# A change to a kernel

A Trainium2 kernel in raw Bass. Each change is traced through the code before it is run; then its result is given, and at the end why.

## The inputs

From the reference program:

~~~python
D_MODEL = 1024
BATCH = 1
SEQ = 512
DEPTH = 1
GRID_W = 64
CTX_LEN = 256
D_CONV = 512
CONV_W = 3
D_RWKV = 512
HEAD_SIZE = 64
N_RWKV_HEADS = D_RWKV // HEAD_SIZE
D_MIX = D_CONV + D_RWKV
D_DECAY_LORA = 64
D_AAA_LORA = 64
D_GATE_LORA = 128
COL_SIZES = (D_CONV, D_CONV, D_CONV, D_RWKV, D_RWKV, D_RWKV, D_GATE_LORA, D_DECAY_LORA, D_DECAY_LORA, D_AAA_LORA, D_AAA_LORA)
COL_SPLITS = (512, 1024, 1536, 2048, 2560, 3072, 3200, 3264, 3328, 3392)
D_IN_PROJ = 3 * D_CONV + 3 * D_RWKV + D_GATE_LORA + 2 * D_DECAY_LORA + 2 * D_AAA_LORA
N_KEYS = 128
N_EXPERTS = N_KEYS * N_KEYS
PEER_HEADS = 8
PEER_TOPK = 16
D_QUERY = 256
D_HALF = D_QUERY // 2
PEER_CHUNK = 128
NORM_EPS = 1e-6
LNX_EPS = 64e-5
kernel_name = 'hybrid_conv_rwkv7_peer_dit_layer'
_drawn_inputs = setup_inputs
def setup_inputs(seed: int = 0) -> dict:
    key = jax.random.key(seed)
    ks = jax.random.split(key, 25)
    L, D = DEPTH, D_MODEL
    def nrm(k, shape, s):
        return jax.random.normal(k, shape, jnp.float32) * s
    return {
        'x': nrm(ks[0], (BATCH, SEQ, D), 1.0),
        'c': nrm(ks[1], (BATCH, D), 1.0),
        'ctx': nrm(ks[2], (BATCH, CTX_LEN, D), 1.0),
        'c_ctx': nrm(ks[3], (D,), 1.0),
        'w_mod': nrm(ks[4], (L, D, 6 * D), 0.5 * D ** -0.5),
        'b_mod': nrm(ks[5], (L, 6 * D), 0.01),
        'norm_gains': 1.0 + nrm(ks[6], (L, 4, D), 0.05),
        'w_in': nrm(ks[7], (L, D, D_IN_PROJ), D ** -0.5),
        'w_out': nrm(ks[8], (L, D_MIX, D), D_MIX ** -0.5),
        'conv_w': nrm(ks[9], (L, CONV_W, D_CONV), CONV_W ** -0.5),
        'tshift_mu': jax.random.uniform(ks[10], (L, 2, 3, D_RWKV), jnp.float32, 0.0, 0.5),
        'decay_w0': jax.random.uniform(ks[11], (L, 2, D_RWKV), jnp.float32, -6.0, 0.0),
        'decay_w2': nrm(ks[12], (L, 2, D_DECAY_LORA, D_RWKV), 0.5 * D_DECAY_LORA ** -0.5),
        'iclr_a0': nrm(ks[13], (L, 2, D_RWKV), 0.5),
        'iclr_a2': nrm(ks[14], (L, 2, D_AAA_LORA, D_RWKV), 0.5 * D_AAA_LORA ** -0.5),
        'gate_w2': nrm(ks[15], (L, D_GATE_LORA, D_RWKV), D_GATE_LORA ** -0.5),
        'k_k': 0.85 + nrm(ks[16], (L, D_RWKV), 0.05),
        'k_a': 1.0 + nrm(ks[17], (L, D_RWKV), 0.05),
        'r_k': nrm(ks[18], (L, N_RWKV_HEADS, HEAD_SIZE), 0.1),
        'lnx_g': 1.0 + nrm(ks[19], (L, D_RWKV), 0.05),
        'lnx_b': nrm(ks[20], (L, D_RWKV), 0.01),
        'peer_wq': nrm(ks[21], (L, D, PEER_HEADS * D_QUERY), D ** -0.5),
        'peer_subkeys': nrm(ks[22], (L, PEER_HEADS, 2, N_KEYS, D_HALF), D_HALF ** -0.5),
        'peer_u': nrm(ks[23], (L, N_EXPERTS, D), D ** -0.5),
        'peer_v': nrm(ks[24], (L, N_EXPERTS, D), D ** -0.5),
    }
def setup_inputs(seed=0):
    import zlib
    import numpy as np
    out = dict(_drawn_inputs(seed))
    spreads = {}
    factors = {'lnx_b': 5.396}
    for name, (base, spread) in spreads.items():
        noise = np.random.default_rng([zlib.crc32(name.encode()), seed]).standard_normal(out[name].shape)
        drawn = base * np.exp(spread * noise) if base else spread * noise
        out[name] = __import__('jax').numpy.asarray(drawn.astype(out[name].dtype))
    for name, factor in factors.items():
        out[name] = (out[name] * factor).astype(out[name].dtype)
    return out
~~~

## The kernel

This version passes the check below. Parts that the changes do not touch are left out, as marked.

~~~python
import concourse.bass as bass
from concourse import mybir
from contextlib import ExitStack
F32 = mybir.dt.float32
U32 = mybir.dt.uint32
ALU = mybir.AluOpType
ACT = mybir.ActivationFunctionType
AX = mybir.AxisListType
P = 128
D = 1024
KT = D // P
T = 512
TC = 256
TT = T + TC
NT = T // P
NTC = TC // P
# ... lines 17 to 19 left out
C = 64
NCH = TT // C
NXC = T // C
NB = 4
MOD_SLABS = [(0, 256), (256, 512), (768, 512), (1280, 512), (1792, 256)]
# ... lines 25 to 27 left out
HEADS = 8
KEYS = 128
# ... lines 30 to 32 left out
NCAND = sum(m * w for _, m, w in ROWS)
# ... lines 34 to 41 left out
RING = 8
def layer(nc, x, c, ctx_in, c_ctx, w_mod, b_mod, norm_gains, w_in, w_out, conv_w, tshift_mu,
          decay_w0, decay_w2, iclr_a0, iclr_a2, gate_w2, k_k, k_a, r_k, lnx_g, lnx_b,
          peer_wq, peer_subkeys, peer_u, peer_v, out):
    with ExitStack() as stack:
        _layer(nc, stack, x, c, ctx_in, c_ctx, w_mod, b_mod, norm_gains, w_in, w_out, conv_w, tshift_mu,
               decay_w0, decay_w2, iclr_a0, iclr_a2, gate_w2, k_k, k_a, r_k, lnx_g, lnx_b,
               peer_wq, peer_subkeys, peer_u, peer_v, out)
def _layer(nc, stack, x, c, ctx_in, c_ctx, w_mod, b_mod, norm_gains, w_in, w_out, conv_w, tshift_mu,
           decay_w0, decay_w2, iclr_a0, iclr_a2, gate_w2, k_k, k_a, r_k, lnx_g, lnx_b,
           peer_wq, peer_subkeys, peer_u, peer_v, out):
# ... lines 53 to 59 stand in the diff
        def __call__(self, *shape):
            n = 1
            for s in shape:
                n *= s
            a = arena[:, self.at:self.at + n]
            self.at += n
            assert self.at <= self.end, (self.at, self.end)
            if len(shape) == 2:
                a = a.rearrange("p (a b) -> p a b", b=shape[1])
            elif len(shape) == 3:
                a = a.rearrange("p (a b c) -> p a b c", b=shape[1], c=shape[2])
            elif len(shape) == 4:
                a = a.rearrange("p (a b c d) -> p a b c d", b=shape[1], c=shape[2], d=shape[3])
            return a
    def sem(name):
        return stack.enter_context(nc.semaphore(name))
    keep = Cut(0)
    ident = keep(P)
    xn = keep(NT, D)
# ... lines 79 to 83 left out
    eps = keep(4)
    silu_col = keep(KT, 2)
    yconv = keep(PAIRS, T)
    bonus = keep(PAIRS, T)
    gate = keep(PAIRS, T)
    pc_all = keep(2 * PAIRS, NCH)
    KEEP_END = keep.at
    cut = Cut(KEEP_END)
    hT = cut(KT, TT)
    wring = cut(3, KT, P)
# ... lines 94 to 99 stand in the diff
    xs = cut(NTC + NT, D)
    pcolA = cut(P)
    cc = cut(2, KT)
    ccs = cut(2, KT)
    ssq = cut(8)
    rstd = cut(8)
    tab = cut(KT, 2)
    assert cut.at <= ARENA - 2048
    cut = Cut(s3)
    lo_w = cut(TT)
# ... lines 110 to 135 left out
    CONV_BANKS = [(0, 2, 3), (5, 6, 7)]
# ... lines 137 to 140 left out
    cut = Cut(KEEP_END)
# ... lines 142 to 163 left out
    assert cut.at <= MOD
    cut = Cut(ARENA - 2048)
# ... lines 166 to 171 left out
    cut = Cut(MOD, ARENA - 2048)
    wmr = cut(KT, 256)
    silb = cut(KT, P)
    rows = cut(4, D)
    g1row, sh2row, a2row, g2row = (rows[:, i, :] for i in range(4))
    cut = Cut(KEEP_END + 8192)
    H2N = cut(NT, D)
    SC = arena[:, KEEP_END:KEEP_END + (NT + 1) * 2048].rearrange("p (t h k) -> p t h k", h=2 * HEADS, k=KEYS)
    brow = arena[:, KEEP_END:KEEP_END + 7 * D]
    ysq = H2N.rearrange("p a b -> p (a b)")[:, 2048:4096].rearrange("p (a x v) -> p a x v", x=NXC, v=DH)
    assert cut.at == KEEP_END + 8192 + 4096
    h2T = cut(KT, T)
    YT = h2T.rearrange("p a b -> p (a b)").rearrange("p (i c) -> p i c", c=P)
    u_ring = cut(RING, D)
    v_ring = cut(RING, D)
    wo = u_ring
    wqA = v_ring.rearrange("p s (k n) -> p s k n", k=KT)
    square_dump5 = cut(D)
# ... lines 190 to 196 stand in the diff
    SCs = cut(2, 2, KEYS)
    scores_left = cut(2, KEYS)
    one_hot = cut(TOPK, NCAND)
    v16a = cut(TOPK)
    i16 = cut(2, TOPK)
    cand = cut(64)
    cand_left = cut(64)
    iot = cut(64)
    top = cut(TOPK)
    pos = cut(TOPK)
    idx = cut(4, TOPK)
    neg_largest = cut(2)
    prob = cut(TOPK)
    exp_sum = cut(2)
    softmax_w = cut(2, TOPK)
    acts = cut(2, TOPK)
# ... lines 213 to 219 stand in the diff
    expert_f32 = table_bank[:, 48:64]
    cand_number = table_bank[:, 64:128]
    v16 = [v16a, v16b]
    square_dump = gate.rearrange("p a b -> p (a b)")[:, 0:512]
    wq2 = yconv.rearrange("p a b -> p (a b)").rearrange("p (s k n) -> p s k n", s=2, k=KT)
    skn = gate.rearrange("p a b -> p (a b)").rearrange("p (s n) -> p s n", n=P)
    skT = bonus.rearrange("p a b -> p (a b)").rearrange("p (s n) -> p s n", n=P)
    qT = arena[:, KEEP_END + 2048:KEEP_END + 3072].rearrange("p (s n) -> p s n", n=T)
    qB = gate.rearrange("p a b -> p (a b)")[:, 1024:1024 + 6 * P].rearrange("p (s n) -> p s n", n=3 * P)
    def v3(a):
        return a.rearrange("p (i c) -> p i c", c=P)
    bk_dram = nc.dram_tensor("bk_scratch", [2 * PAIRS, P, NCH * P], F32, kind="Internal").ap()
    kr_dram = nc.dram_tensor("kr_scratch", [2 * PAIRS, P, NCH * P], F32, kind="Internal").ap()
    vs_dram = nc.dram_tensor("vs_scratch", [PAIRS, P, NCH * P], F32, kind="Internal").ap()
    tri_dram = nc.dram_tensor("tri_scratch", [2 * 2 * NB * TRI], F32, kind="Internal").ap()
    inv_dram = nc.dram_tensor("inv_scratch", [2, 2 * NB * 8, SUB * SUB], F32, kind="Internal").ap()
    cond_loaded = sem("cond_loaded")
    param_rows_loaded = sem("param_rows_loaded")
    latents_loaded = [sem(f"latents_loaded{i}") for i in range(NT)]
    context_loaded = [sem(f"context_loaded{i}") for i in range(NTC)]
    wmod_loaded = [sem(f"wmod_loaded{i}") for i in range(len(MOD_SLABS))]
    constants_made = sem("constants_made")
    silu_made = sem("silu_made")
# ... lines 243 to 248 stand in the diff
    rstd_made = sem("rstd_made")
    vector_steps = sem("vector_steps")
    normed_rows = sem("normed_rows")
    rows_transposed = sem("rows_transposed")
    hT_latent = sem("hT_latent_columns")
    hT_context = sem("hT_context_columns")
    win_loaded = [sem(f"win_loaded{i}") for i in range(3)]
    projections_made = sem("projections_made")
    projections_evacuated = sem("projections_evacuated")
    lora_loaded = sem("lora_loaded")
# ... lines 259 to 320 left out
    subkeys_moved = sem("subkeys_moved")
    queries_done = sem("queries")
    queries_moved = sem("queries_moved")
    scores_done = sem("scores")
    scores_moved = sem("scores_moved")
    late_queries = sem("late_queries")
    late_queries_moved = sem("late_queries_moved")
    late_scores_done = sem("late_scores")
    late_scores_moved = sem("late_scores_moved")
# ... lines 330 to 347 left out
    block = stack.enter_context(nc.Block())
    x_v = x[0].rearrange("(t p) d -> t p d", p=P)
    ctx_v = ctx_in[0].rearrange("(t p) d -> t p d", p=P)
    wmod_v = w_mod[0].rearrange("(p k) n -> p k n", k=KT)
# ... lines 352 to 362 left out
    FV = {"kv": 1, "ge": 2, "go": 3}
    BP = {"a0": 1, "z0": 2, "a1": 3, "t0": 4, "x1": 5, "q": 6}
    BS = {"x0": 1, "q": 2}
    BV = {"z": 1, "x": 2, "a0": 3, "z0": 4, "a1": 5, "x1": 6}
    NFP, NFS, NFV, NBP, NBS, NBV = (len(t) for t in (FP, FS, FV, BP, BS, BV))
    SUB_STEPS = 2 * (SUB - 2) + 2
    NBLK = 3 * PAIRS
    def bcast(m, rows, cols):
        w = cols.stop - cols.start
        return m[rows, cols].unsqueeze(1).broadcast_to([rows.stop - rows.start, NB, w])
# ... lines 373 to 378 stand in the diff
        for n in range(NBLK):
            p, b = n // 3, n % 3
            nxt = ((n + 1) // 3, (n + 1) % 3) if n + 1 < NBLK else None
            chain = ((n - 1) // 3, (n - 1) % 3) if n else None
            do(p, b, nxt, chain)
        tail()
    def sync4(sp):
        sp.wait_ge(stage3_vector_done, PAIRS + 2)
        def front_loads(p, b):
            n = 3 * p + b
# ... lines 389 to 434 left out
        def row_load(p, j):
            if p or j:
                sp.wait_ge(modulation_rows, 4 * p + j)
            at = p * D + 2 * D + 256 * j
            sp.dma_start(wmr, wmod_v[:, :, at:at + 256]).then_inc(wmod_row_weights, 16)
# ... lines 440 to 505 left out
    def pool4(pool):
# ... lines 507 to 515 left out
        nc.gpsimd.tensor_copy(silb, silu_col[:, :, 0:1].broadcast_to([P, KT, P])).then_inc(silu_spread, 1)
        S = slice(0, 8 * 2 * NB)
# ... lines 518 to 541 left out
    def scalar4(act):
        def copies(cp, cb, i, which):
            for d in range(2):
# ... lines 545 to 549 left out
                elif (cb, i) == (2, 3):
# ... lines 551 to 553 left out
                nc.scalar.activation(Yb[HIGH, xc, d, which, :], src[HIGH, 0:DH], ACT.Identity)
                nc.scalar.activation(Yb[LOW, xc, d, which, :], src[LOW, DH:P], ACT.Identity).then_inc([y_from_state, y_from_chunk][which][d], 1)
# ... lines 556 to 562 left out
        def mod_row(p, j):
            act.wait_ge(modulation_rows, 4 * p + j + 1)
            nc.scalar.activation(rows[:, p, 256 * j:256 * j + 256], C1[j % 2][:, P:P + 256], ACT.Identity).then_inc(modulation_rows_moved, 1)
        def front_copies(p, b):
            n = 3 * p + b
            for d in range(2):
# ... lines 569 to 571 left out
                nc.scalar.activation(BKTs[n % 2][:, d], v3(W1[d][:, :]), ACT.Identity).then_inc(front_scalar[d], 1)
# ... lines 573 to 576 left out
                nc.scalar.activation(v3(SV[:, b, d]), v3(W2[d][:, :]), ACT.Identity).then_inc(front_scalar[d], 1)
        def front_turned(p, b):
            n = 3 * p + b
            for d in range(1, -1, -1):
                act.wait_ge(front_products[d], NFP * n + FP["nT"])
                nc.scalar.activation(MBDs[n % 2][:, d], v3(W2[d][:, :]), ACT.Identity).then_inc(front_scalar[d], 1)
# ... lines 583 to 585 left out
        def do(p, b, nxt, chain):
# ... lines 587 to 599 left out
            for d in range(2):
                act.wait_ge(back_products[d], NBP * n + BP["t0"])
                nc.scalar.activation(XX[:, d], v3(W2[d][:, :]), ACT.Identity).then_inc(back_scalar[d], 1)
# ... lines 603 to 608 left out
            for d in range(2):
# ... lines 610 to 612 left out
                nc.scalar.activation(v3(QQ[:, b, d]), v3(W2[d][:, :]), ACT.Identity).then_inc(back_scalar[d], 1)
# ... lines 614 to 620 left out
    def vector4(dve):
        def split(cp, cb, i):
# ... lines 623 to 627 left out
            for d in range(2):
# ... lines 629 to 632 left out
                nc.vector.scalar_tensor_tensor(TMPS[:, d], v3(SV[:, cb, d])[:, ci], pc_all[:, 2 * cp + d, c:c + 1],
                                               v3(KVP[:, cb, d])[:, ci], ALU.mult, ALU.add).then_inc(state_decayed[d], 1)
        def advance(cp, cb, i):
# ... lines 636 to 638 left out
            for d in range(2):
                ci = ITEMS[d][i]
                c = NB * ORDER[d][cb] + ci
                dst = v3(SV[:, nb, d])[:, ITEMS[d][ni]]
# ... lines 643 to 656 left out
        def even_products(p, b):
            n = 3 * p + b
            BKT = BKTs[n % 2]
            for d in range(2):
                dve.wait_ge(front_products[d], NFP * n + FP["kv"])
                pc = pc_all[:, 2 * p + d, NB * ORDER[d][b]:NB * ORDER[d][b] + NB]
                nc.vector.tensor_tensor(v3(KVP[:, b, d]), v3(W1[d][:, :]), pc.unsqueeze(2).broadcast_to([P, NB, P]),
                                        ALU.mult).then_inc(front_vector[d], 1)
                g = v3(W2[d][:, :])
# ... lines 666 to 670 left out
                nc.vector.tensor_tensor(v3(LE[:, b, d])[HIGH], g[HIGH], bcast(msk_e[:, d], HIGH, ALL), ALU.mult).then_inc(front_vector[d], 1)
        def masked_odd(p, b):
            n = 3 * p + b
            BKT = BKTs[n % 2]
            for d in range(2):
                g = v3(W1[d][:, :])
                dve.wait_ge(front_products[d], NFP * n + FP["go"])
                nc.vector.tensor_tensor(v3(LO[:, b, d])[LOW], g[LOW], bcast(msk_o[:, d], LOW, ALL), ALU.mult)
# ... lines 679 to 681 left out
        def base(n, dst, w, name):
            for d in range(2):
                at = 2 * NB * (d if w == 0 else 1 - d) + NB * d
                src = base_rows[:, at:at + NB].unsqueeze(2).broadcast_to([P, NB, P // SUB, SUB])
# ... lines 686 to 692 left out
        def do(p, b, nxt, chain):
# ... lines 694 to 710 left out
            for d in range(2):
                dve.wait_ge(back_products[d], NBP * n + BP["a0"])
                nc.vector.tensor_tensor(AA[:, d], v3(W1[d][:, :]), bcast(lvl[:, d, 0], ALL, ALL), ALU.mult).then_inc(back_vector[d], 1)
            if chain:
                advance(*chain, 1)
            for d in range(2):
                dve.wait_ge(back_products[d], NBP * n + BP["z0"])
                nc.vector.tensor_tensor(ZZ[:, d], v3(W2[d][:, :]), ZZ[:, d], ALU.add).then_inc(back_vector[d], 1)
            if chain:
                split(*chain, 2)
            for d in range(2):
                dve.wait_ge(back_products[d], NBP * n + BP["a1"])
                nc.vector.tensor_tensor(AA[:, d], v3(W1[d][:, :]), bcast(lvl[:, d, 1], ALL, ALL), ALU.mult).then_inc(back_vector[d], 1)
            if chain:
                advance(*chain, 2)
            for d in range(2):
                dve.wait_ge(back_products[d], NBP * n + BP["x1"])
                nc.vector.tensor_tensor(XX[:, d], v3(W1[d][:, :]), XX[:, d], ALU.add).then_inc(back_vector[d], 1)
# ... lines 729 to 739 left out
    def tensor4(pe):
        def read_state(cp, cb, i):
            for d in range(2):
# ... lines 743 to 752 left out
                nc.tensor.matmul(C1[d][:, 0:DH], v3(LE[:, cb, d])[:, ci], v3(SV[:, cb, d])[:, ci, 0:DH], start=True, stop=True)
                nc.tensor.matmul(C1[d][:, DH:P], v3(LO[:, cb, d])[:, ci], v3(SV[:, cb, d])[:, ci, DH:P], start=True,
                                 stop=True).then_inc(state_read[d], 1)
        def apply_chunk(cp, cb, i):
            for d in range(2):
# ... lines 758 to 766 left out
                nc.tensor.matmul(C2[d][:, 0:P], v3(QQ[:, cb, d])[:, ci], RB[:, d], start=True, stop=True).then_inc(chunk_applied[d], 1)
        def mod_row(p, j):
# ... lines 769 to 780 left out
            for k in range(KT):
                m = nc.tensor.matmul(C1[j % 2][:, P:P + 256], silb[:, k, :], wmr[:, k, :], start=k == 0, stop=k == KT - 1)
# ... lines 783 to 787 left out
        def turn_inputs(p, b):
            n = 3 * p + b
            for d in range(2):
# ... lines 791 to 794 left out
                elif n:
                    pe.wait_ge(front_scalar[d], NFS * n)
                four(lambda i: nc.tensor.transpose(W1[d][:, P * i:P * i + P], BKs[:, d, i], ident), front_products[d])
                four(lambda i: nc.tensor.transpose(W2[d][:, P * i:P * i + P], VSs[:, d, i], ident), front_products[d])
        def key_values(p, b):
            n = 3 * p + b
            BKT = BKTs[n % 2]
            for d in range(2):
                pe.wait_ge(front_scalar[d], NFS * n + FS["vT"])
                four(lambda i: nc.tensor.matmul(W1[d][:, P * i:P * i + P], BKT[:, d, i], v3(SV[:, b, d])[:, i],
# ... lines 805 to 815 left out
        def turn_triangles(p, b):
            n = 3 * p + b
            for d in range(1, -1, -1):
                pe.wait_ge(front_vector[d], NFV * n + FV["go"])
                four(lambda i: nc.tensor.transpose(W2[d][:, P * i:P * i + P], NBD[:, d, i], ident), front_products[d])
# ... lines 821 to 825 left out
        def do(p, b, nxt, chain):
# ... lines 827 to 865 left out
            for d in range(2):
                four(lambda i: nc.tensor.transpose(W2[d][:, P * i:P * i + P], ZZ[:, d, i], ident), back_products[d])
# ... lines 868 to 882 left out
                four(lambda i: nc.tensor.matmul(W2[d][:, P * i:P * i + P], XX[:, d, i], BKT[:, d, i],
                                                start=True, stop=True), back_products[d])
            if chain:
                apply_chunk(*chain, 3)
        def tail():
            for i in range(NB):
                read_state(PAIRS - 1, 2, i)
                apply_chunk(PAIRS - 1, 2, i)
        steps4(front, do, tail)
    wout_v = w_out[0].rearrange("(k p) n -> p k n", p=P)
# ... lines 893 to 898 stand in the diff
            sp.dma_start(wo[:, 4 * i:4 * i + 4], wout_v[:, 4 * i:4 * i + 4]).then_inc(wout_loaded[i], 16)
        sp.dma_start(brow[:, 0:4 * D], b_mod[0, 2 * D:6 * D].unsqueeze(0).broadcast_to([P, 4 * D])).then_inc(rows_loaded, 16)
        sp.dma_start(brow[:, 4 * D:7 * D], norm_gains[0, 1:4].rearrange("g d -> (g d)").unsqueeze(0)
                     .broadcast_to([P, 3 * D])).then_inc(rows_loaded, 16)
        for i in range(8):
            sp.dma_start(wqA[:, i], wq_v[:, :, P * i:P * i + P]).then_inc(wq_half_loaded[i // 4], 16)
        sp.wait_ge(y_gated, 2 * PAIRS)
        sp.dma_start(skn, skey_v).then_inc(subkeys_loaded, 16)
        for i in range(8, HS):
            if i % 4 == 0:
                sp.wait_ge(queries_done, i // 4 - 1)
            sp.dma_start(wqA[:, i % 8], wq_v[:, :, P * i:P * i + P]).then_inc(wq_half_loaded[i // 4 % 2], 16)
        sp.wait_ge(mixer_output, NT)
        for i in range(HS):
            if i >= 2:
                sp.wait_ge(late_queries, i - 1)
            sp.dma_start(wq2[:, i % 2], wq_v[:, :, P * i:P * i + P]).then_inc(wq_loaded[i % 2], 16)
# ... lines 916 to 918 left out
    def scalar5(act):
# ... lines 920 to 924 left out
        for p in range(PAIRS):
            for b in range(2):
                act.wait_ge(y_transposed, 2 * p + b + 1)
                bank = v3(psum[4 + (2 * p + b) % 4][:, :])
                for rows, cols in ((LOW, slice(DH, P)), (HIGH, slice(0, DH))):
                    o = yrw[rows, p, 256 * b:256 * b + 256].rearrange("p (i c) -> p i c", c=DH)
                    i = nc.scalar.activation(o, bank[rows, :, cols], ACT.Identity, bias=par[rows, p, LNX_B:LNX_B + 1],
# ... lines 932 to 937 left out
        def columns(t):
            for h in range(2):
                act.wait_ge(h2_transposed, 2 * t + h + 1)
                nc.scalar.activation(h2T[:, 4 * h:4 * h + 4, P * t:P * t + P], v3(psum[2 * t + h][:, :]),
                                     ACT.Identity).then_inc(h2_columns, 1)
        for t in range(NT):
# ... lines 944 to 951 left out
            act.wait_ge(norm1_vector, 5 * t + 1)
            put(nc.scalar.activation(stats5[:, 80 + t:81 + t], stats5[:, 76 + t:77 + t], ACT.Sqrt, bias=eps[:, 0:1], scale=1.0 / D))
            act.wait_ge(norm1_vector, 5 * t + 4)
            act.wait_ge(norm1_scalar, n[0])
            put(nc.scalar.activation(square_dump5, xn[:, t, :], ACT.Square, accum_out=stats5[:, 84 + t:85 + t]))
            act.wait_ge(norm1_scalar, n[0])
            put(nc.scalar.activation(stats5[:, 88 + t:89 + t], stats5[:, 84 + t:85 + t], ACT.Sqrt, bias=eps[:, 0:1], scale=1.0 / D))
        act.wait_ge(rows_finished, 5)
        for b in range(4):
            act.wait_ge(subkeys_transposed, b + 1)
# ... lines 962 to 970 stand in the diff
                for h in range(2):
                    nc.scalar.activation(SCs[:, h], SC[:, 0, 2 * h:2 * h + 2, :], ACT.Identity).then_inc(scores_staged, 1)
            if b == 1:
                nc.scalar.activation(h2cur, H2N[:, 0, :], ACT.Identity).then_inc(h2_current, 1)
                act.wait_ge(experts_chosen, 1)
                nc.scalar.activation(prob, top, ACT.Exp, bias=neg_largest[:, 0:1], accum_out=exp_sum[:, 0:1]).then_inc(probabilities_raised, 1)
        columns(NT - 1)
    def vector5(dve):
        n = [0]
        def put(i):
# ... lines 981 to 1004 left out
        nc.vector.tensor_tensor(rows.rearrange("p a b -> p (a b)"), rows.rearrange("p a b -> p (a b)"), brow[:, 0:4 * D],
                                ALU.add).then_inc(rows_finished, 1)
        dve.wait_ge(rows_finished, 1)
        nc.vector.tensor_tensor(g1row, g1row, brow[:, 4 * D:5 * D], ALU.mult).then_inc(rows_finished, 1)
        nc.vector.scalar_tensor_tensor(a2row, a2row, 1.0, brow[:, 5 * D:6 * D], ALU.add, ALU.mult).then_inc(rows_finished, 1)
        nc.vector.tensor_tensor(g2row, g2row, brow[:, 6 * D:7 * D], ALU.mult).then_inc(rows_finished, 2)
# ... lines 1011 to 1016 left out
        for t in range(NT):
# ... lines 1018 to 1032 left out
    def tensor5(pe):
        def project_out(t, ks):
            for k in ks:
                a = (yconv if k < PAIRS else yrw)[:, k % PAIRS, P * t:P * t + P]
                for h in range(2):
                    m = nc.tensor.matmul(psum[2 * t + h][:, :], a, wo[:, k, 512 * h:512 * h + 512],
                                         start=k == 0, stop=k == KT - 1)
# ... lines 1040 to 1047 left out
        for b in range(8):
            if b >= 4:
                pe.wait_ge(y_affine, b - 3)
            for i in range(4):
                m = nc.tensor.transpose(psum[4 + b % 4][:, P * i:P * i + P], YT[:, 4 * b + i, :], ident)
            m.then_inc(y_transposed, 1)
        project_out(1, range(4))
        def columns(t):
            pe.wait_ge(h2_rows, 2 * t + 2)
            for h in range(2):
                for k in range(4):
                    m = nc.tensor.transpose(psum[2 * t + h][:, P * k:P * k + P],
                                            H2N[:, t, P * (4 * h + k):P * (4 * h + k) + P], ident)
                m.then_inc(h2_transposed, 1)
        pe.wait_ge(wout_loaded[1], 16)
        pe.wait_ge(y_gated, 2 * PAIRS)
        for t in range(NT):
            project_out(t, range(4 if t < 2 else 0, KT)).then_inc(mixer_output, 1)
            if t:
                columns(t - 1)
        pe.wait_ge(subkeys_loaded, 16)
        pe.wait_ge(h2_columns, 4)
        for b in range(4):
            for i in range(4):
                m = nc.tensor.transpose(psum[b][:, P * i:P * i + P], skn[:, 4 * b + i], ident)
            m.then_inc(subkeys_transposed, 1)
# ... lines 1074 to 1096 stand in the diff
            queries(b)
            scores(b)
        columns(NT - 1)
    PO = [psum[6], psum[7]]
    NSL = TOPK
    out_v = out[0].rearrange("(t p) d -> t p d", p=P)
    def tiles6(engine, body, tail):
        body(0, True)
        with engine.Fori(1, NT) as t:
            body(t, False)
        tail()
    def sync6(sp):
        with sp.Fori(0, NT) as t:
            sp.wait_ge(final_vector, 4 * t + 8)
            sp.dma_start(out_v[t], out_tile).then_inc(output_stored, 16)
        sp.wait_ge(output_stored, 16 * NT + 16)
    def pool6(pool):
        pool.wait_ge(h2_rows, 2 * NT)
# ... lines 1115 to 1124 left out
        def body(t, first):
            for h in range(HEADS):
                g = t * HEADS + h
                pool.wait_ge(experts_chosen, g + 1)
                for j in range(NSL):
# ... lines 1130 to 1134 left out
                    elif not first:
                        gather(1, g - 1, HEADS - 1, j, False)
        def tail():
            for j in range(NSL):
                gather(1, NT * HEADS - 1, HEADS - 1, j, False)
        tiles6(pool, body, tail)
    def scalar6(act):
        def stage_scores(t, h):
            g = t * HEADS + h
            nc.scalar.activation(SCs[:, h % 2], SC[:, t, 2 * h:2 * h + 2, :], ACT.Identity).then_inc(scores_staged, 1)
        def diags(g, hp):
            for j in range(NSL):
                if not (isinstance(g, int) and g == 0 and j < 4):
                    act.wait_ge(experts_added, NSL * g + j - 3)
                nc.scalar.activation(diag[:, j % 4], ident, ACT.Identity, scale=expert_w[:, hp % 2, j:j + 1]).then_inc(weight_diagonals, 1)
        def exps(g):
            act.wait_ge(experts_chosen, g + 1)
            act.wait_ge(probabilities, 2 * g)
            nc.scalar.activation(prob, top, ACT.Exp, bias=neg_largest[:, 0:1], accum_out=exp_sum[:, 0:1]).then_inc(probabilities_raised, 1)
        def finish(t):
            act.wait_ge(experts_added, NSL * HEADS * (t + 1))
            act.wait_ge(final_vector, 4 * t + 4)
            nc.scalar.activation(square_dump[:, 0:512], PO[0][:, :], ACT.Square, accum_out=final_stats[:, 0:1]).then_inc(final_scalar, 1)
            act.wait_ge(final_scalar, 3 * t + 1)
            nc.scalar.activation(square_dump[:, 0:512], PO[1][:, :], ACT.Square, accum_out=final_stats[:, 1:2]).then_inc(final_scalar, 1)
# ... lines 1160 to 1171 stand in the diff
                if h == 0 and not first:
                    act.wait_ge(dots, NSL * g)
                    nc.scalar.activation(h2cur, H2N[:, t, :], ACT.Identity).then_inc(h2_current, 1)
                if first:
                    late_scores(h)
                    if h == HEADS - 2:
                        act.wait_ge(late_scores_moved, 4)
                act.wait_ge(experts_chosen, g + 1)
                if h < HEADS - 2:
                    stage_scores(t, h + 2)
# ... lines 1182 to 1191 left out
        def tail():
            g = NT * HEADS
            act.wait_ge(expert_weights, g)
            diags(g - 1, HEADS - 1)
            finish(NT - 1)
        tiles6(act, body, tail)
    def vector6(dve):
# ... lines 1199 to 1228 left out
        def candidates(g):
            linked(g, 5)
            at = 0
            for r, m, w in ROWS:
                nc.vector.tensor_tensor(cand[:, at:at + m * w].rearrange("p (a b) -> p a b", b=w),
                                        v16a[:, r:r + m].unsqueeze(2).broadcast_to([P, m, w]),
                                        v16b[:, 0:w].unsqueeze(1).broadcast_to([P, m, w]), ALU.add)
                i = nc.vector.scalar_tensor_tensor(cand_number[:, at:at + m * w].rearrange("p (a b) -> p a b", b=w),
                                                   u16[:, 0, r:r + m].unsqueeze(2).broadcast_to([P, m, w]), float(KEYS),
                                                   i16fb[:, 0:w].unsqueeze(1).broadcast_to([P, m, w]), ALU.mult, ALU.add)
                at += m * w
# ... lines 1240 to 1290 left out
        def topk_beside(g, hp, j):
            if j == 0:
                best_keys(g, hp)
            elif j == 1:
                keys_left(g, hp)
            elif j == 2:
                next_keys(g)
            elif j == 3:
                next_places(g)
                key_numbers(g)
            elif j == 4:
                candidates(g)
            elif j == 5:
                best_pairs(g, False)
                pairs_left(g)
            elif j == 6:
                next_pairs(g)
                next_pair_places(g)
            elif j == 7:
                places(g)
                place_found(g)
            elif j == 8:
# ... lines 1313 to 1338 left out
        def body(t, first):
            for h in range(HEADS):
# ... lines 1341 to 1345 left out
                for j in range(NSL):
# ... lines 1347 to 1350 left out
                    nc.vector.tensor_tensor_reduce(u_ring[:, j % RING, :], u_ring[:, j % RING, :], h2cur, 1.0, 0.0, ALU.mult, ALU.add,
# ... lines 1352 to 1356 left out
                if h == 0 and not first:
                    finish(t - 1)
        tiles6(dve, body, lambda: finish(NT - 1))
    def tensor6(pe):
        def experts(g, hp, first):
            for j in range(NSL):
                pe.wait_ge(weight_diagonals, NSL * g + j + 1)
                pe.wait_ge(v_rows[j % RING], 32 * g + 16 * (j // RING) + 16)
                for h in range(2):
                    m = nc.tensor.matmul(PO[h][:, :], diag[:, j % 4], v_ring[:, j % RING, 512 * h:512 * h + 512],
# ... lines 1367 to 1389 stand in the diff
        def body(t, first):
            for h in range(HEADS):
                g = t * HEADS + h
                if first:
                    late_scores(h)
                if h:
                    if h == 1 and not first:
                        pe.wait_ge(final_vector, 4 * t + 4)
                    experts(g - 1, h - 1, first)
                elif not first:
                    experts(g - 1, HEADS - 1, False)
        tiles6(pe, body, lambda: experts(NT * HEADS - 1, HEADS - 1, False))
# ... lines 1402 to 1405 left out
    def _(sp):
        sp.dma_start(cc[:, 0, :], c[0].rearrange("(p k) -> p k", k=KT)).then_inc(cond_loaded, 16)
        sp.dma_start(cc[:, 1, :], c_ctx.rearrange("(p k) -> p k", k=KT)).then_inc(cond_loaded, 16)
        def mod_slab(i):
            at, w = MOD_SLABS[i]
            sp.dma_start(wm[i], wmod_v[:, :, at:at + w]).then_inc(wmod_loaded[i], 16)
        mod_slab(0)
        mod_slab(1)
        for t in range(NTC):
# ... lines 1415 to 1428 left out
        for t in range(2, NT):
# ... lines 1430 to 1433 left out
        sp.wait_ge(hT_latent, KT)
        sp.wait_ge(hT_context, KT)
# ... lines 1436 to 1466 left out
    def _(pool):
# ... lines 1468 to 1472 left out
        put(nc.gpsimd.memset(ident, 0.0))
# ... lines 1474 to 1479 left out
        put(nc.gpsimd.affine_select(out=ident, in_=ident, compare_op=ALU.not_equal, fill=1.0, base=0,
# ... lines 1481 to 1484 left out
        pool.wait_ge(hT_latent, KT)
        pool.wait_ge(hT_context, KT)
# ... lines 1487 to 1497 left out
                apart(pool)
                pool.dma_start(bk_dram[2 * p + d], BKb[:, d].rearrange("p a b -> p (a b)")).then_inc(spilled_done, 16)
                pool.dma_start(kr_dram[2 * p + d], KRb[:, d].rearrange("p a b -> p (a b)")).then_inc(spilled_done, 16)
        spills(0)
        with pool.Fori(1, PAIRS) as p:
            spills(p)
        for stage in later_stages["pool"]:
            stage(pool)
    @block.scalar
    def _(act):
# ... lines 1508 to 1514 stand in the diff
            else:
                act.wait_ge(latents_loaded[i - NTC], 16)
                src = xn[:, i - NTC, :]
            nc.scalar.activation(sq, src, ACT.Square, accum_out=ssq[:, i:i + 1]).then_inc(square_sums, 1)
# ... lines 1519 to 1524 stand in the diff
            nc.scalar.activation(hT[:, k, TC:TT], psum[LATENT_BANKS[k]][:, 0:T], ACT.Identity, bias=shsc[:, k, 0:1],
                                 scale=tab[:, k, 0:1]).then_inc(hT_latent, 1)
        act.wait_ge(projections_made, 1)
        nc.scalar.activation(lo_w[:, TC:TT], psum[0][:, 0:T], ACT.Tanh)
        nc.scalar.activation(lo_w[:, 0:TC], psum[1][:, 0:TC], ACT.Tanh).then_inc(projections_evacuated, 1)
        act.wait_ge(projections_made, 2)
        nc.scalar.activation(lo_a[:, TC:TT], psum[2][:, 0:T], ACT.Identity)
        nc.scalar.activation(lo_a[:, 0:TC], psum[3][:, 0:TC], ACT.Identity).then_inc(projections_evacuated, 1)
        act.wait_ge(projections_made, 3)
        nc.scalar.activation(lo_g, psum[4][:, 0:T], ACT.Sigmoid).then_inc(projections_evacuated, 1)
        def pair(p, first):
# ... lines 1536 to 1558 left out
            nc.scalar.activation(kraw[:, XO:XO + T], psum[0][:, 0:T], ACT.Identity)
            nc.scalar.activation(kraw[:, CO:CO + TC], psum[1][:, 0:TC], ACT.Identity).then_inc(projections_evacuated, 1)
# ... lines 1561 to 1563 left out
            nc.scalar.activation(rraw[:, 1:1 + T], psum[2][:, 0:T], ACT.Identity).then_inc(projections_evacuated, 1)
# ... lines 1565 to 1568 left out
            nc.scalar.activation(vraw[:, XO:XO + T], psum[3][:, 0:T], ACT.Identity)
            nc.scalar.activation(vraw[:, CO:CO + TC], psum[4][:, 0:TC], ACT.Identity).then_inc(projections_evacuated, 1)
# ... lines 1571 to 1579 left out
            nc.scalar.activation(VSb[0:DH, :, DH:P], v_c[0:DH], ACT.Identity).then_inc(vs_ready, 1)
            nc.scalar.activation(VSb[DH:P, :, 0:DH], v_c[DH:P], ACT.Identity).then_inc(vs_ready, 1)
            act.wait_ge(aux_products, 7 * p + 5)
            nc.scalar.activation(gate[:, p, :], psum[2][:, 0:T], ACT.Identity).then_inc(aux_evacuated, 1)
# ... lines 1584 to 1590 left out
        with act.Fori(0, PAIRS // 2) as qq:
            for e in range(2):
# ... lines 1593 to 1595 left out
                nc.scalar.activation(conv_in[e], psum[CONV_BANKS[e][0]][:, 0:T], ACT.Identity).then_inc(projections_evacuated, 1)
# ... lines 1597 to 1599 left out
    def _(dve):
        n_dv = [0]
        dve.wait_ge(silu_made, 1)
        nc.vector.tensor_tensor(silu_col.rearrange("p k v -> p v k"), cc, ccs, ALU.mult).then_inc(silu_made, 1)
        def normed(t):
            src = ctxn[:, t, :] if t < NTC else xn[:, t - NTC, :]
            dve.wait_ge(roots_made, t + 1)
            nc.vector.reciprocal(rstd[:, t:t + 1], rstd[:, t:t + 1]).then_inc(rstd_made, 1)
            dve.wait_ge(rstd_made, t + 1)
            nc.vector.tensor_scalar(xs[:, t, :], src, rstd[:, t:t + 1], None, ALU.mult).then_inc(normed_rows, 1)
        for t in range(NTC):
            normed(t)
        dve.wait_ge(params_transposed, 1)
        nc.vector.tensor_copy(pcolA[:, 0:24], psum[1][:, 0:24]).then_inc(param_columns_made, 1)
        dve.wait_ge(params_transposed, 2)
        nc.vector.tensor_copy(par[:, 0:PAIRS].rearrange("p r i -> p i r"),
                              psum[7][:, 0:4 * NPAR].rearrange("p (i r) -> p i r", r=PAIRS)).then_inc(param_columns_made, 1)
        dve.wait_ge(constants_made, 10)
# ... lines 1618 to 1624 stand in the diff
        dve.wait_ge(mod_columns_made, 1)
        nc.vector.tensor_scalar(tab, shsc[:, 8:16], 1.0, None, ALU.add).then_inc(mod_columns_made, 1)
        dve.wait_ge(mod_columns_made, 2)
        nc.vector.tensor_tensor(tab, tab, pcolA[:, 16:24].unsqueeze(2).broadcast_to([P, 8, 2]),
                                ALU.mult).then_inc(mod_columns_made, 1)
        dve.wait_ge(mod_columns_made, 3)
        for k in range(KT):
            dve.wait_ge(rows_transposed, [1, 1, 1, 1, 3, 3, 6, 6][k])
            nc.vector.tensor_scalar(hT[:, k, 0:TC], psum[CONTEXT_BANKS[k // 2]][:, TC * (k % 2):TC * (k % 2) + TC],
                                    tab[:, k, 1:2], shsc[:, k, 1:2], ALU.mult, ALU.add).then_inc(hT_context, 1)
# ... lines 1635 to 1638 left out
        def pair(p, first):
# ... lines 1640 to 1674 left out
            def products(d):
# ... lines 1676 to 1693 left out
                at = C - 1 if d == 0 else 0
                nc.vector.tensor_copy(pc_all[:, p * 2 + d, :], f2[:, :, at]).then_inc(pair_dir_ready, 1)
# ... lines 1696 to 1723 left out
        with dve.Fori(0, PAIRS // 2) as qq:
            for e in range(2):
                q = 2 * qq + e
                banks = CONV_BANKS[e]
# ... lines 1728 to 1731 left out
                nc.vector.tensor_tensor(t2[:, 0:T], conv_in[e], psum[banks[1]][:, 0:T], ALU.mult).then_inc(conv_steps, 1)
# ... lines 1733 to 1737 left out
                                               ALU.mult, ALU.add).then_inc(conv_steps, 1)
                dve.wait_ge(conv_steps, 4 * q + 11)
                nc.vector.scalar_tensor_tensor(o[:, :, :-1], z[:, :, 1:], pp[:, CV2:CV2 + 1], o[:, :, :-1],
                                               ALU.mult, ALU.add).then_inc(conv_steps, 1)
                dve.wait_ge(conv_steps, 4 * q + 12)
                dve.wait_ge(projections_made, 3 * q + 3 * PAIRS + 6)
                nc.vector.tensor_tensor(yconv[:, q, :], psum[banks[2]][:, 0:T], cs[:, 0:T], ALU.mult).then_inc(stage3_vector_done, 1)
        for stage in later_stages["vector"]:
            stage(dve)
    @block.tensor
# ... lines 1748 to 1762 stand in the diff
                m = nc.tensor.transpose(psum[CONTEXT_BANKS[k // 2]][:, at:at + P], xs[:, t, P * k:P * k + P], ident)
# ... lines 1764 to 1787 stand in the diff
            turn_context(k + 1).then_inc(rows_transposed, 1)
            for e in range(2):
                pe.wait_ge(hT_latent, k + e - 3)
                for t in range(NT):
                    m = turn_latent(k + e, t)
                m.then_inc(rows_transposed, 1)
        def project(j, bx, bc, loads):
            pe.wait_ge(win_loaded[j], loads)
            for k in range(KT):
                m = nc.tensor.matmul(psum[bx][:, 0:T], wring[:, j, k, :], hT[:, k, TC:TT], start=k == 0, stop=k == KT - 1)
                if bc is not None:
                    m = nc.tensor.matmul(psum[bc][:, 0:TC], wring[:, j, k, :], hT[:, k, 0:TC], start=k == 0, stop=k == KT - 1)
            m.then_inc(projections_made, 1)
        pe.wait_ge(win_loaded[0], 16)
        for k in range(KT):
            pe.wait_ge(hT_latent, k + 1)
            nc.tensor.matmul(psum[0][:, 0:T], wring[:, 0, k, :], hT[:, k, TC:TT], start=k == 0, stop=k == KT - 1)
            pe.wait_ge(hT_context, k + 1)
            m = nc.tensor.matmul(psum[1][:, 0:TC], wring[:, 0, k, :], hT[:, k, 0:TC], start=k == 0, stop=k == KT - 1)
# ... lines 1807 to 1885 left out
~~~

## The check

Each version is built for the chip and then run in the instruction-level simulator with its race detector on. The run must end, and the outputs must be finite and agree with the reference within bounds. A version can fail by a data race, a semaphore race, a deadlock, NaN or inf, wrong values, a read of memory that it has not written, or a refusal by the build. The simulator fills memory that was never written with NaN and refuses most reads of bytes that still belong to an earlier tile. The race detector takes semaphore waits and drains, with what follows from them, as order. Queue order serves between TensorE's matmuls and transposes, except in the row-tile case below; on another engine it does not order a compute instruction's write after an earlier compute instruction's read, whatever the distance. It also counts as data races, when nothing orders them, two engines on one PSUM bank and 32-partition quadrant, reads included; two matmuls from different row tiles of one tiling mode into one bank and quadrant; and two Pool instructions in which different Q7 cores both read or both write the same 16 partitions, the cores being counted from each operand's start partition. A wait on an engine's compute instruction covers its earlier compute instructions. Most reads of SBUF or PSUM bytes last written under another tensor's name are refused, padding included.

## Change 1, to the kernel above

~~~diff
--- before.py
+++ after.py
@@ -53,7 +53,8 @@
     ARENA = 53120
     MOD = ARENA - 2048 - 7 * D
     arena = stack.enter_context(nc.sbuf_tensor("arena", [P, ARENA], F32))
-    psum = [stack.enter_context(nc.psum_tensor(f"bank{i}", [P, 512], F32)) for i in range(8)]
+    psum_all = stack.enter_context(nc.psum_tensor("banks", [P, 8 * 512], F32))
+    psum = [psum_all[:, 512 * i:512 * i + 512] for i in range(8)]
     class Cut:
         def __init__(self, at, end=ARENA):
             self.at, self.end = at, end
@@ -94,6 +95,7 @@
     s3 = cut.at
     ctxn = cut(NTC, D)
     wm = [cut(KT, w) for _, w in MOD_SLABS]
+    modrow = cut(2 * D)
     prow = cut(P)
     prow2 = cut(P)
     sq = cut(D)
@@ -190,7 +192,7 @@
     stats5 = cut(96)
     yrw = arena[:, ARENA - 2048:].rearrange("p (a b) -> p a b", b=T)
     normed5 = arena[:, KEEP_END:KEEP_END + D]
-    h2cur = arena[:, ARENA - 2048:ARENA - 1024]
+    h2cur = psum_all[:, 4 * 512:6 * 512]
     out_tile = arena[:, ARENA - 1024:]
     cut = Cut(cut.at, MOD + 6 * D)
     diag = cut(4, P)
@@ -213,7 +215,7 @@
     gelu_dot = cut(2, TOPK)
     expert_w = cut(2, TOPK)
     final_stats = cut(8)
-    table_bank = psum[5]
+    table_bank = psum[3]
     v16b = table_bank[:, 0:16]
     i16fb = table_bank[:, 16:32]
     posf = table_bank[:, 32:48]
@@ -243,6 +245,7 @@
     params_transposed = sem("params_transposed")
     param_columns_made = sem("param_columns_made")
     mod_products = sem("mod_products")
+    mod_rows_moved = sem("mod_rows_moved")
     mod_columns_made = sem("mod_columns_made")
     square_sums = sem("square_sums")
     roots_made = sem("roots_made")
@@ -373,6 +376,7 @@
     MOD_BLOCKS = [[0], [1], [2, 3]]
     CONTEXT_BANKS = [2, 5, 2, 5]
     LATENT_BANKS = [3, 4, 6, 7, 3, 4, 6, 7]
+    MOD_ROWS = [psum[6][0:2, 0:256], psum[7][0:2, :], psum[6][0:2, :], psum[3][0:2, :], psum[1][0:2, 0:256]]
     LOW, HIGH, ALL = slice(0, DH), slice(DH, P), slice(0, P)
     def steps4(front, do, tail):
         front(0, 0)
@@ -893,6 +897,9 @@
     wq_v = peer_wq[0].rearrange("(k p) n -> p k n", p=P)
     skey_v = peer_subkeys[0].rearrange("h s k d -> k (h s) d")
     HS = 2 * HEADS
+    QUERY_BANKS, SCORE_BANKS = [0, 2, 1, 0], [1, 0, 2, 1]
+    def late_banks(h):
+        return [(4 * h + m) % 3 for m in (0, 1)], [(4 * h + m) % 3 for m in (2, 3)]
     def sync5(sp):
         sp.wait_ge(y_summed, PAIRS)
         for i in range(2):
@@ -962,9 +969,9 @@
             nc.scalar.activation(skT[:, 4 * b:4 * b + 4], v3(psum[b][:, :]), ACT.Identity).then_inc(subkeys_moved, 1)
         for b in range(4):
             act.wait_ge(queries_done, b + 1)
-            nc.scalar.activation(qT[:, b % 2], psum[4 - 2 * (b % 2)][:, :], ACT.Identity).then_inc(queries_moved, 1)
+            nc.scalar.activation(qT[:, b % 2], psum[QUERY_BANKS[b]][:, :], ACT.Identity).then_inc(queries_moved, 1)
             act.wait_ge(scores_done, b + 1)
-            nc.scalar.activation(SC[:, 0, 4 * b:4 * b + 4], v3(psum[b % 2][:, :]), ACT.Identity).then_inc(scores_moved, 1)
+            nc.scalar.activation(SC[:, 0, 4 * b:4 * b + 4], v3(psum[SCORE_BANKS[b]][:, :]), ACT.Identity).then_inc(scores_moved, 1)
             if b == 0:
                 act.wait_ge(scores_moved, 1)
                 act.wait_ge(h2_rows, 2 * NT)
@@ -1074,23 +1081,22 @@
         def queries(b):
             pe.wait_ge(wq_half_loaded[b % 2], 64 * (b // 2 + 1))
             if b >= 2:
-                pe.wait_ge(queries_moved, b - 1)
+                pe.wait_ge(scores_moved, b - 1)
             elif b:
                 pe.wait_ge(subkeys_moved, 3)
             else:
                 pe.wait_ge(h2_columns, 6)
+                pe.wait_ge(subkeys_moved, 1)
             for i in range(4):
                 for k in range(KT):
-                    m = nc.tensor.matmul(psum[4 - 2 * (b % 2)][:, P * i:P * i + P], wqA[:, 4 * (b % 2) + i, k, :], h2T[:, k, 0:P],
+                    m = nc.tensor.matmul(psum[QUERY_BANKS[b]][:, P * i:P * i + P], wqA[:, 4 * (b % 2) + i, k, :], h2T[:, k, 0:P],
                                          start=k == 0, stop=k == KT - 1)
             m.then_inc(queries_done, 1)
         def scores(b):
             pe.wait_ge(subkeys_moved, 4)
             pe.wait_ge(queries_moved, b + 1)
-            if b >= 2:
-                pe.wait_ge(scores_moved, b - 1)
             for i in range(4):
-                m = nc.tensor.matmul(psum[b % 2][:, P * i:P * i + P], qT[:, b % 2, P * i:P * i + P], skT[:, 4 * b + i],
+                m = nc.tensor.matmul(psum[SCORE_BANKS[b]][:, P * i:P * i + P], qT[:, b % 2, P * i:P * i + P], skT[:, 4 * b + i],
                                      start=True, stop=True)
             m.then_inc(scores_done, 1)
         for b in range(4):
@@ -1160,12 +1166,13 @@
             act.wait_ge(final_vector, 4 * t + 5)
             nc.scalar.activation(final_stats[:, 3:4], final_stats[:, 2:3], ACT.Sqrt, bias=eps[:, 0:1], scale=1.0 / D).then_inc(final_scalar, 1)
         def late_scores(h):
+            query_banks, score_banks = late_banks(h)
             for a in range(2):
                 act.wait_ge(late_queries, 2 * h + a + 1)
-                nc.scalar.activation(qB[:, a], psum[2 + a][:, 0:3 * P], ACT.Identity).then_inc(late_queries_moved, 1)
+                nc.scalar.activation(qB[:, a], psum[query_banks[a]][:, 0:3 * P], ACT.Identity).then_inc(late_queries_moved, 1)
             for a in range(2):
                 act.wait_ge(late_scores_done, 2 * h + a + 1)
-                nc.scalar.activation(SC[:, 1:NT, 2 * h + a, :], v3(psum[a][:, 0:3 * P]), ACT.Identity).then_inc(late_scores_moved, 1)
+                nc.scalar.activation(SC[:, 1:NT, 2 * h + a, :], v3(psum[score_banks[a]][:, 0:3 * P]), ACT.Identity).then_inc(late_scores_moved, 1)
         def body(t, first):
             for h in range(HEADS):
                 g = t * HEADS + h
@@ -1367,23 +1374,27 @@
                                          start=hp == 0 and j == 0, stop=hp == HEADS - 1 and j == NSL - 1)
                 m.then_inc(experts_added, 1)
         def late_scores(h):
+            query_banks, score_banks = late_banks(h)
             for a in range(2):
                 i = 2 * h + a
                 pe.wait_ge(wq_loaded[a], 16 * h + 16)
                 if h:
-                    pe.wait_ge(late_queries_moved, i - 1)
+                    if a == 0:
+                        pe.wait_ge(late_queries_moved, 2 * h)
+                    else:
+                        pe.wait_ge(late_scores_moved, 2 * h - 1)
+                else:
+                    pe.wait_ge(scores_moved, 4)
                 for k in range(KT):
-                    m = nc.tensor.matmul(psum[2 + a][:, 0:3 * P], wq2[:, a, k, :], h2T[:, k, P:T], start=k == 0, stop=k == KT - 1)
+                    m = nc.tensor.matmul(psum[query_banks[a]][:, 0:3 * P], wq2[:, a, k, :], h2T[:, k, P:T], start=k == 0, stop=k == KT - 1)
                 m.then_inc(late_queries, 1)
             for a in range(2):
                 i = 2 * h + a
                 pe.wait_ge(late_queries_moved, i + 1)
-                if h:
-                    pe.wait_ge(late_scores_moved, i - 1)
-                else:
-                    pe.wait_ge(scores_moved, 4)
+                if h and a == 0:
+                    pe.wait_ge(late_scores_moved, 2 * h)
                 for t in range(3):
-                    m = nc.tensor.matmul(psum[a][:, P * t:P * t + P], qB[:, a, P * t:P * t + P], skT[:, i],
+                    m = nc.tensor.matmul(psum[score_banks[a]][:, P * t:P * t + P], qB[:, a, P * t:P * t + P], skT[:, i],
                                          start=True, stop=True)
                 m.then_inc(late_scores_done, 1)
         pe.wait_ge(h2_columns, 2 * NT)
@@ -1508,7 +1519,16 @@
         act.wait_ge(cond_loaded, 32)
         nc.scalar.activation(ccs, cc, ACT.Sigmoid).then_inc(silu_made, 1)
         act.wait_ge(constants_made, 6)
+        def move_mod_rows(i):
+            at, w = MOD_SLABS[i]
+            act.wait_ge(mod_products, i + 1)
+            nc.scalar.activation(modrow[0:2, at:at + w], MOD_ROWS[i], ACT.Identity).then_inc(mod_rows_moved, 1)
         for i in range(NTC + NT):
+            if i == NTC:
+                move_mod_rows(0)
+                move_mod_rows(1)
+            elif i == NTC + 2:
+                move_mod_rows(2)
             if i < NTC:
                 act.wait_ge(context_loaded[i], 16)
                 src = ctxn[:, i, :]
@@ -1519,6 +1539,8 @@
             act.wait_ge(square_sums, i + 1)
             nc.scalar.activation(rstd[:, i:i + 1], ssq[:, i:i + 1], ACT.Sqrt, bias=eps[:, 0:1],
                                  scale=1.0 / D).then_inc(roots_made, 1)
+        move_mod_rows(3)
+        move_mod_rows(4)
         act.wait_ge(mod_columns_made, 3)
         for k in range(KT):
             act.wait_ge(rows_transposed, [2, 2, 2, 2, 4, 5, 7, 8][k])
@@ -1618,7 +1640,7 @@
         nc.vector.tensor_copy(mix_diag, head_ones).then_inc(param_columns_made, 1)
         for t in range(NTC, NTC + NT):
             normed(t)
-        dve.wait_ge(mod_products, len(MOD_SLABS))
+        dve.wait_ge(mod_products, len(MOD_SLABS) + 1)
         dve.wait_ge(param_columns_made, 3)
         nc.vector.tensor_tensor(shsc, psum[0][:, 0:32].rearrange("p (a b) -> p a b", b=2),
                                 pcolA[:, 0:16].unsqueeze(2).broadcast_to([P, 16, 2]), ALU.add).then_inc(mod_columns_made, 1)
@@ -1748,15 +1770,18 @@
     def _(pe):
         pe.wait_ge(constants_made, 8)
         pe.wait_ge(silu_made, 2)
+        def mod_rows(i):
+            _, w = MOD_SLABS[i]
+            pe.wait_ge(wmod_loaded[i], 16)
+            for k in range(KT):
+                m = nc.tensor.matmul(MOD_ROWS[i], silu_col[:, k, :], wm[i][:, k, :], start=k == 0, stop=k == KT - 1)
+            m.then_inc(mod_products, 1)
         def mod_columns(i):
             at, w = MOD_SLABS[i]
-            pe.wait_ge(wmod_loaded[i], 16)
-            for j in range(w // P):
-                o = 2 * (at // P + j)
-                for k in range(KT):
-                    m = nc.tensor.matmul(psum[0][:, o:o + 2], wm[i][:, k, P * j:P * j + P], silu_col[:, k, :],
-                                         start=k == 0, stop=k == KT - 1)
-            m.then_inc(mod_products, 1)
+            pe.wait_ge(mod_rows_moved, i + 1)
+            for j in range(at // P, (at + w) // P):
+                m = nc.tensor.transpose(psum[0][:, 2 * j:2 * j + 2], modrow[0:2, P * j:P * j + P], ident[0:2, 0:2])
+            return m
         def turn_context(k):
             for t in range(NTC):
                 at = TC * (k % 2) + P * t
@@ -1764,24 +1789,30 @@
             return m
         def turn_latent(k, t):
             return nc.tensor.transpose(psum[LATENT_BANKS[k]][:, P * t:P * t + P], xs[:, NTC + t, P * k:P * k + P], ident)
-        mod_columns(0)
-        mod_columns(1)
+        mod_rows(0)
+        mod_rows(1)
         pe.wait_ge(normed_rows, NTC)
         for k in range(4):
             m = turn_context(k)
         m.then_inc(rows_transposed, 1)
-        mod_columns(2)
+        mod_columns(0)
+        mod_rows(2)
+        mod_columns(1)
         pe.wait_ge(param_rows_loaded, 16 * 20)
         nc.tensor.transpose(psum[1][:, 0:24], prow[0:24, :], ident[0:24, 0:24]).then_inc(params_transposed, 1)
         nc.tensor.transpose(psum[7][:, 0:4 * NPAR], prow2[0:4 * NPAR, :], ident[0:4 * NPAR, 0:4 * NPAR]).then_inc(params_transposed, 1)
-        mod_columns(3)
+        mod_rows(3)
+        mod_columns(2)
         pe.wait_ge(param_columns_made, 2)
+        pe.wait_ge(mod_rows_moved, 4)
         for t in range(NT):
             pe.wait_ge(normed_rows, NTC + t + 1)
             for k in range(4):
                 m = turn_latent(k, t)
         m.then_inc(rows_transposed, 1)
-        mod_columns(4)
+        mod_rows(4)
+        mod_columns(3)
+        mod_columns(4).then_inc(mod_products, 1)
         def later_columns(k):
             pe.wait_ge(hT_context, k - 2)
             turn_context(k)
~~~

### Trace

**Step 1. The diff in order.**
- PSUM becomes one tensor `banks` of [128, 4096] fp32; `psum[i]` is a 512-column slice.
- `modrow = cut(2 * D)` adds 2048 columns before `prow`; `prow`, `sq`, `xs`, `pcolA` and `tab` shift.
- `h2cur` moves from SBUF to banks 4 and 5.
- `table_bank` moves from bank 5 to bank 3.
- `mod_rows_moved` and `MOD_ROWS` (banks 6, 7, 6, 3, 1) are new.
- `QUERY_BANKS`, `SCORE_BANKS` and `late_banks` rotate over banks 0 to 2, in Scalar and PE code, with changed waits.
- The Scalar prologue gains five row moves; the Vector wait rises from 5 to 6.
- PE computes modulation as [2, w] rows, then transposes to bank 0.

**Step 2. One PSUM tensor.** The tensor takes 4096*4 = 16 KiB per partition, which is all of PSUM. Slice i starts at 2048*i bytes, so it is exactly bank i. Every visible matmul stays inside one slice. All readers and writers now share one tensor name, so no foreign-name read arises.

**Step 3. Does `modrow` fit under `cut.at <= ARENA - 2048` = 51072?** After `s3`: 2048 + 16384 + 2048 + 256 + 1024 + 6144 + 128 + 64 = 28096. Before it: `hT` 6144 and `wring` 3072. The end is KEEP_END + 37312. Lines 79 to 83 are left out, but the passing stage 5 cut bounds KEEP_END. Up to `stats5` it uses 8192 + 4096 + 4096 + 8192 + 8192 + 1024 + 96 = 33888. Then come `diag` 512, `SCs` 512, `scores_left` 256, `one_hot` at least 800 (the 50 pairs whose rank product is at most 16), and 492 small columns: 2572. The limit is `MOD + 6 * D` = 50048, hence KEEP_END <= 13588. The new end is at most 50900 columns, or 203600 bytes, against 204288. It fits if NCAND is at least 50, as top-16 coverage needs.

**Step 4. Do the new rows give the same values?** `silu_col[:, k, :]` is [128, 2] and `wm[i][:, k, :]` is [128, w], so the output is [2, w] and w <= 512. It matches `psum[6][0:2, 0:256]`, `psum[7][0:2, :]` and the rest. The moves fill 0-256, 256-768, 768-1280, 1280-1792 and 1792-2048. The transposes run j = 0-1, 2-5, 6-9, 10-13, 14-15 into columns 2j and 2j+1. The old `o = 2 * (at // P + j)` named the same places. All 32 columns are written. Bank 0 receives only transposes, so cleared `has_written` bits harm no sum.

**Step 5. Prologue bank hand-offs.** PE writes rows 0 in bank 6 and rows 1 in bank 7. `mod_columns(0)` waits `mod_rows_moved` 1, and only then does `mod_rows(2)` reuse bank 6. `mod_columns(1)` waits 2, then the parameter transpose enters bank 7. Bank 1 is read by Vector before `param_columns_made` 1. PE waits 2 before `mod_rows(4)` takes bank 1. Rows 3 use bank 3, and `pe.wait_ge(mod_rows_moved, 4)` precedes `turn_latent` into banks 3, 4, 6, 7. Value 4 also covers both bank 6 reads. Context transposes use banks 2 and 5 only.
The last use is bank 1 again by the first projection. It needs `hT_context` 1, hence `mod_products` 6, hence `mod_rows_moved` 5. Ordered.

**Step 6. Can the prologue deadlock?** Scalar does i = 0, 1, then moves 0 and 1, which need products 1 and 2. PE issues those before waiting for `normed_rows` 2, and Vector gets `roots_made` 2 from i = 0, 1. Scalar then does i = 2, 3 and move 2. PE reaches `mod_rows(2)` after moved 1. Scalar does i = 4, 5 and move 3. PE reaches `mod_rows(3)` after moved 2 and the parameter load. PE then needs moved 3, `param_columns_made` 2 and moved 4, none of which needs a latent transpose. Move 4 needs `mod_rows(4)`, after normed rows 6, which Vector gives from roots 6 with no wait on rows. The final count is five rows plus one, matching `len(MOD_SLABS) + 1`. The Sync loads in 1415-1428 are left out. The printed chain has no cycle.

**Step 7. Stage 5 banks.** Subkey transposes occupy 0 to 3.
- b=0: the query in bank 0 waits `subkeys_moved` 1; the score in bank 1 waits 4.
- b=1: the query in bank 2 waits 3; the score in bank 0 waits `queries_moved` 2, past the read of query 0.
- b=2: the query in bank 1 waits `scores_moved` 1, its last reader; the score in bank 2 waits `queries_moved` 3, past query 1.
- b=3: the query in bank 0 waits `scores_moved` 2; the score in bank 1 waits `queries_moved` 4, past query 2.

The removed wait in `scores` is therefore unnecessary. `qT[:, 0]` is rewritten only after Scalar's wait on `scores_done`.

**Step 8. Late rotation.** The item order is q0, q1, s0, s1 with number 4h + m and bank number % 3. A reuse must follow the read of the item three earlier.
- h=0: queries in 0 and 1 wait `scores_moved` 4; s0 in bank 2 is also covered; s1 in bank 0 waits `late_queries_moved` 2.
- h=1: q0 in bank 1 waits late queries 2; q1 in bank 2 waits late scores 1; s0 in bank 0 waits late scores 2; s1 in bank 1 waits late queries 4, past q0.
- h=7: q0 in bank 1 waits 14, q1 in bank 2 waits scores 13, s0 in bank 0 waits scores 14, s1 in bank 1 waits queries 16.

Each threshold is exactly the old reader. Scalar drains in the same order, so no cycle forms.

**Step 9. `h2cur` in banks 4 and 5.** Is the Scalar write at b=1 clear of earlier users? Scalar has waited `h2_rows` 2*NT, covering Vector's mixer reads. `queries_done` follows PE's wait on `h2_columns` 6, so Scalar's own column reads are ordered too. PE's remaining columns go to banks 6 and 7. For t=1, `act.wait_ge(dots, NSL * g)` waits 128, all dots of tile 0; for t=3 it waits 384. Vector's wait on `h2_current` is left out and unchanged. The dot instruction has `u_ring` in SBUF and one PSUM input, within the Trainium skill's PSUM limit of one tensor input. The 1024-element fp32 write crosses into the next bank of the same partition; the skill's SBUF page measures Scalar writes doing so correctly.

**Step 10. `table_bank` in bank 3.** PE's last write there is subkey block 3, read by `subkeys_moved` 4, before `scores_staged` 1. Late banks never name 3. Vector therefore has the bank alone in stage 6, and Scalar may rewrite banks 4 and 5 beside it. `candidates` still takes one PSUM input per instruction. The first table write sits in left-out lines; it needs staged scores in the printed data flow.

**Step 11. Shifted SBUF.** Stage 3 cuts from `s3` overlay some of the shifted names. PE reads `modrow` before `mod_products` 6, and the printed Sync and Pool waits on `hT_latent` and `hT_context` follow that. Left-out cuts and loads cannot be checked further.

**Step 12. Weighing.** No fault was followed to a failure. The riskiest new access is Scalar's rewrite of `h2cur` in banks 4 and 5 while Vector works; `act.wait_ge(dots, NSL * g)` and the move of `table_bank` to bank 3 close it. The residual risk is the narrow arena sum and unseen early stage 3 loads. The forecast is that the version passes.

Verdict before the run: it passes the check (chance of passing: 88 in 100).

### Result

The version passed the check. It also gave the right result on a Trainium2 chip.

## Why change 1 passed

A near version failed with a data race:

~~~text
PsumBankConflict: PSUM bank conflict (core 0): Activation READ(banks) and the earlier PE WRITE(banks) both use PSUM bank 0, partitions 0-31, and nothing orders them: the earlier instruction is PE instruction #80 and engine Activation is only synchronized with PE instructions through #76.
Prior Instruction I-10956 :  PE Matmult out=[dt.float32@banks_set+26:[[4096, 128], [1, 2]]] in=[dt.float32@arena_set:[[53120, 2], [1, 2]], dt.float32@arena_set+40178:[[53120, 2], [1, 128]]] start_tensor_calc=True stop_tensor_calc=True is_transpose=True tile_size=(32, 128) tile_position=(0, 0) 
[cut]
~~~

From that version to this one:

~~~diff
--- before.py
+++ after.py
@@ -377,5 +377,5 @@
     CONTEXT_BANKS = [2, 5, 2, 5]
     LATENT_BANKS = [3, 4, 6, 7, 3, 4, 6, 7]
-    MOD_ROWS = [psum[6][0:2, 0:256], psum[7][0:2, :], psum[6][0:2, :], psum[3][0:2, :], psum[0][0:2, 256:512]]
+    MOD_ROWS = [psum[6][0:2, 0:256], psum[7][0:2, :], psum[6][0:2, :], psum[3][0:2, :], psum[1][0:2, 0:256]]
     LOW, HIGH, ALL = slice(0, DH), slice(DH, P), slice(0, P)
     def steps4(front, do, tail):
~~~

The easiest place to break is the last modulation slab. PE issues `mod_rows(4)` and, with no wait on its move, `mod_columns(3)`, four transposes (j = 10 to 13) into bank 0. Scalar's `move_mod_rows(4)` waits only `mod_products` 5, which `mod_rows(4)` raises. Its read can therefore overlap those transposes. Here it reads `psum[1][0:2, 0:256]`, a different bank, so they may run together. `mod_columns(4)` waits `mod_rows_moved` 5.

The near version put slab 4 in `psum[0][0:2, 256:512]`. Its message names a transpose at `banks_set+26`: 2j = 26, j = 13, the last of `mod_columns(3)`. Activation was ordered through #76, PE's instruction before the four, and the transpose is #80. Disjoint columns did not help: the PSUM page makes the hazard per bank and 32-partition quadrant, and the message says bank 0, partitions 0-31. The printed part of the message does not name the Activation instruction. Counting PE's matmuls and transposes from its start makes #76 the last matmul of `mod_rows(4)`, which raises `mod_products` to 5. In the near version `move_mod_rows(4)` waits for exactly that count and is the only row move that reads bank 0.

Bank 1 is safe on its other sides. PE waits `param_columns_made` 2 before `mod_rows(4)`, after Vector's read of `psum[1][:, 0:24]`. The first projection into bank 1 waits `hT_context` 1, which follows `mod_products` 6 and so the slab 4 move.

The trace in hindsight. Step 5 decided it, by tracing bank 1 before and after `mod_rows(4)`; it did not spell out that `mod_columns(3)`, in bank 0, may overlap the move, in bank 1.

Step 8 is false in "Each threshold is exactly the old reader": at h=1 the second score waits `late_queries_moved` 4, while the first query's read is count 3. For the bank alone the wait is stronger than needed.

Step 9 is false in "measures Scalar writes doing so": the page measured a later step of one 2 KiB row, not a contiguous run across banks. The pass on the chip settles this write.

The arena doubt is settled: +40178 with j = 13 gives KEEP_END 10866 and an end of 48178, under 51072. Steps 3, 6, 9, 10 and 11 leaned partly on left-out lines; the passing run settles their doubts.

To carry over. When matmul results are staged through PSUM rows and then transposed into a shared bank, list what PE issues after each producing matmul before the reader has finished, and give the staged rows a bank those instructions do not write; disjoint columns of the same bank and quadrant are not enough.
